# A change to a kernel

A Trainium2 kernel in raw Bass. Each change is traced through the code before it is run; then its result is given, and at the end why.

## The inputs

From the reference program:

~~~python
D_MODEL = 1024
BATCH = 1
SEQ = 256
DEPTH = 2
CHUNK = 64
Q_BLOCK = 128
N_MIXERS = 2
EPS = 1e-6
A_HEADS = 8
A_LAT = 128
IDX_HEADS = 8
IDX_DIM = 64
TOPK_MAX = 256
A_Q_COLS = A_HEADS * A_LAT
A_IN_COLS = A_Q_COLS + A_LAT + IDX_HEADS * IDX_DIM + IDX_DIM + IDX_HEADS
B_HEADS = D_MODEL // 256
B_DK = D_MODEL // B_HEADS
B_DV = 2 * B_DK
B_IN_COLS = 2 * D_MODEL + 2 * (B_HEADS * B_DV)
ROPE_BASE = 10000.0
D_FF = 2816
CONV_W = 3
N_A = (DEPTH + N_MIXERS - 1) // N_MIXERS
N_B = DEPTH // N_MIXERS
DEPTH_2 = 1
D_INNER = 2 * D_MODEL
SSD_HEAD_DIM = 64
SSD_HEADS = D_INNER // SSD_HEAD_DIM
SSD_GROUPS = 4
SSD_HEADS_PER_GROUP = SSD_HEADS // SSD_GROUPS
SSD_STATE = 128
CONV_WIDTH = 4
CHUNK_2 = 128
XBC_WIDTH = D_INNER + 2 * SSD_GROUPS * SSD_STATE
DT_MIN = 0.001
DT_MAX = 0.1
POOL_WINDOWS = (2, 4, 8, 16)
POOL_GROUPS = len(POOL_WINDOWS)
POOL_WIDTH = D_MODEL
POOL_GROUP_WIDTH = POOL_WIDTH // POOL_GROUPS
N_BRANCHES = 2
D_FF_2 = 4 * D_MODEL
N_MOD = 6
NORM_EPS = 1e-5
def setup_inputs(seed=0):
    out = dict(first_inputs(seed))
    for name, value in second_inputs(seed + 1).items():
        if name != "x":
            out[name + "_2"] = value
    return out
def setup_inputs(seed=0):
    import zlib
    import numpy as np
    out = dict(_drawn_inputs(seed))
    spreads = {}
    factors = {'a_q_g': 8.0,
     'a_k_g': 7.49,
     'b_out_g': 5.631,
     'f_conv_b': 4.674,
     'b_ada_2': 3.62,
     'norm_mix_w_2': 2.911,
     'conv_b_2': 36.677,
     'd_skip_2': 156.948,
     'ssd_norm_w_2': 5.224,
     'norm_mlp_w_2': 3.694}
    for name, (base, spread) in spreads.items():
        noise = np.random.default_rng([zlib.crc32(name.encode()), seed]).standard_normal(out[name].shape)
        drawn = base * np.exp(spread * noise) if base else spread * noise
        out[name] = __import__('jax').numpy.asarray(drawn.astype(out[name].dtype))
    for name, factor in factors.items():
        out[name] = (out[name] * factor).astype(out[name].dtype)
    return out
~~~

## The kernel

This version passes the check below. Parts that the changes do not touch are left out, as marked.

~~~python
from contextlib import ExitStack
import numpy as np
import concourse.bass as bass
from concourse import mybir
F32 = mybir.dt.float32
F32R = mybir.dt.float32r
BF16 = mybir.dt.bfloat16
ALU = mybir.AluOpType
ACT = mybir.ActivationFunctionType
AX = mybir.AxisListType
P = 128
SEQ, DM = 256, 1024
NT = DM // P
NB = SEQ // P
FF_PAIRS = 2816 // P
MLP_TILES = 4 * DM // P
# ... lines 17 to 19 left out
EPS_A, EPS_B = 1e-6, 1e-5
# ... lines 21 to 24 left out
RING = 6
SLAB = 8 * P
# ... lines 27 to 29 left out
S_B = S_FFN0 + 3 * FF_PAIRS
S_BOUT = S_B + 12 * HEADS_B
S_FFN1 = S_BOUT + 2 * NT
S_DT = S_FFN1 + 3 * FF_PAIRS
S_GRP = S_DT + 1
S_GATE = S_GRP + 12 * GROUPS
GATES_FIRST = 12
S_POOL = S_GATE + GATES_FIRST
S_MERGE = S_GATE + 2 * NT + 2
# ... lines 39 to 44 stand in the diff
    ("ffn0", 8 * FF_PAIRS), ("ffn1", 8 * FF_PAIRS), ("out_g", 16), ("b_ada", 48), ("mix_w", NT),
    ("grp", 38 * GROUPS), ("dt_bias", 1), ("a_log", 1), ("pool_scale", NT), ("mlp_w", NT), ("final_w", NT),
]
COL, PARAMS = {}, 0
for _name, _w in _widths:
    COL[_name] = PARAMS
    PARAMS += _w
_widths = [("ident", P), ("ones", P), ("halves", 2), ("dup", P), ("cos", SEQ), ("sin", SEQ), ("decay", HEADS_B * SEEN),
           ("admit", SEEN), ("tri", SEEN), ("ramp", 4 * 16)]
# ... lines 54 to 57 left out
def val(base, it=None, step=0):
    return base if it is None else it * step + base
class Steps:
    def __init__(self, eng, sem):
        self.eng, self.sem, self.n, self.it, self.per = eng, sem, 0, None, 0
# ... lines 63 to 67 left out
        self.it, self.per, self.start = it, per, self.n
    def leave(self, turns):
        assert self.n - self.start == self.per, (self.n - self.start, self.per)
        self.n, self.it, self.per = self.start + self.per * turns, None, 0
def build(nc, x, stream, ada, c_rows, params, consts, out):
    ctx = ExitStack()
    with ctx:
# ... lines 75 to 78 left out
        w_raw = sb("w_raw", [P, RING, SLAB])
        w_hi = sb("w_hi", [P, RING, SLAB], F32R)
        w_lo = sb("w_lo", [P, RING, SLAB], F32R)
# ... lines 82 to 84 left out
        b_hi, b_lo = b_both[:, :, 0], b_both[:, :, 1]
        n_both, n_hi, n_lo = b_both[:, NT:2 * NT], b_hi[:, NT:2 * NT], b_lo[:, NT:2 * NT]
# ... lines 87 to 91 left out
        sq = sb("sq", [P, NT, SEQ])
# ... lines 93 to 95 left out
        rs_var, rs_root, rs_t = (sb(f"rs_{n}", [P, 24]) for n in ("var", "root", "t"))
# ... lines 97 to 100 left out
        eps_cols = {EPS_A: eps_col[:, 0:1], EPS_B: eps_col[:, 1:2]}
# ... lines 102 to 104 left out
        ps = ctx.enter_context(nc.psum_tensor("ps", [P, 8, 512], F32))
        top = [0]
        def area(*shape):
            n = int(np.prod(shape))
            piece = arena[:, top[0]:top[0] + n]
            top[0] += n
            assert top[0] <= ARENA, top[0]
            names = " ".join(f"d{i}" for i in range(len(shape)))
            if len(shape) == 1:
                return piece
            return piece.rearrange(f"p ({names}) -> p {names}", **{f"d{i}": s for i, s in enumerate(shape)})
# ... lines 116 to 121 left out
        w_landed = [sem(f"w_landed{i}") for i in range(RING)]
        w_hi_ready, w_lo_ready = sem("w_hi_ready"), sem("w_lo_ready")
        w_used = sem("w_used")
# ... lines 125 to 128 left out
        var_ready, root_ready = sem("var_ready"), sem("root_ready")
        diag_ready, spread_ready, inv_ready = sem("diag_ready"), sem("spread_ready"), sem("inv_ready")
        vec_step, act_step = sem("vec_step"), sem("act_step")
        down_done = sem("down_done")
        RS = [0, 5, 6, 11, 12, 17]
        RS_KEYS, RS_INDEX, RS_Q, RS_Q_LATE, RS_RET, RS_SSD, RS_FINAL = 1, 2, 3, 4, 7, 13, 18
        VARS = [RS[0], RS_KEYS, RS_INDEX, RS_Q, RS_Q_LATE, RS[2], RS_FINAL, RS_FINAL + 1]
# ... lines 136 to 144 left out
        def split_hi(act, s, it=None, ds=0):
            act.wait_ge(w_landed[s % RING], val(16 * (s // RING + 1), it, 16 * ds // RING))
            if s >= RING:
                act.wait_ge(w_used, val(s - RING + 1, it, ds))
            act.activation(w_hi[:, s % RING], w_raw[:, s % RING], ACT.Copy).then_inc(w_hi_ready, 1)
        def split_lo(dve, s, it=None, ds=0):
            dve.wait_ge(w_hi_ready, val(s + 1, it, ds))
            dve.tensor_tensor(w_lo[:, s % RING], w_raw[:, s % RING], w_hi[:, s % RING].bitcast(F32),
                              ALU.subtract).then_inc(w_lo_ready, 1)
        def slab_ready(pe, s, it=None, ds=0):
            pe.wait_ge(w_lo_ready, val(s + 1, it, ds))
        def mm3(pe, o, wh, wl, xh, xl, start, stop, shared=False):
            pe.matmul(o, wh, xh, start=start, stop=False, skip_group_check=shared)
            pe.matmul(o, wh, xl, start=False, stop=False, skip_group_check=shared)
            return pe.matmul(o, wl, xh, start=False, stop=stop, skip_group_check=shared)
        def slab_gemm(pe, s, o, hi, lo, it=None, ds=0, first=True, last=True, each=None):
# ... lines 161 to 167 left out
            mm.then_inc(w_used, 1)
        def two_slabs(pe, s, outs, hi, lo, each):
            slab_ready(pe, s + 1)
            for k in range(NT):
                each(k)
                t = slice(k * P, (k + 1) * P)
                for i, o in enumerate(outs):
                    n = (s + i) % RING
                    mm = mm3(pe, o, w_hi[:, n, t], w_lo[:, n, t], hi[:, k], lo[:, k], k == 0, k == NT - 1)
                    if k == NT - 1:
                        mm.then_inc(w_used, 1)
        def both_slab(pe, s, bank, both, it=None, ds=0, first=True, last=True):
# ... lines 180 to 184 left out
            mm.then_inc(w_used, 1)
        def down_slab(pe, s, hi, lo, first, last, it=None, ds=0, tiles=range(NT)):
            slab_ready(pe, s, it, ds)
            for m in tiles:
# ... lines 189 to 192 left out
                if last and m in (1, 3, 5):
                    mm.then_inc(down_done, 1)
            if m == NT - 1:
                mm.then_inc(w_used, 1)
# ... lines 197 to 211 left out
        def add_squares(dve, i, j, n, base):
            dve.wait_ge(sq_added, base)
            dve.tensor_tensor(sq[:, i:i + n].rearrange("p m t -> p (m t)"), sq[:, i:i + n].rearrange("p m t -> p (m t)"),
                              sq[:, j:j + n].rearrange("p m t -> p (m t)"), ALU.add).then_inc(sq_added, 1)
# ... lines 216 to 226 left out
        def add_four(dve, n, per, it):
            for i, width in enumerate((2, 1)):
                dve.wait_ge(sq_added, val(n + i, it, per))
                dve.tensor_tensor(sq[:, 0:width].rearrange("p m t -> p (m t)"), sq[:, 0:width].rearrange("p m t -> p (m t)"),
                                  sq[:, width:2 * width].rearrange("p m t -> p (m t)"), ALU.add).then_inc(sq_added, 1)
# ... lines 232 to 241 left out
        def act_root(act, r, n):
            act.wait_ge(var_ready, VARS.index(r) + 1)
            act.activation(rs_root[:, 0:n], rs_var[:, 0:n], ACT.Abs_reciprocal_sqrt).then_inc(root_ready, 1)
        def rsqrt(dve, step, r, n, o, done=None):
            dve.wait_ge(root_ready, r + 1)
            step(dve.scalar_tensor_tensor(out=rs_t[:, 0:n], in0=rs_root[:, 0:n], scalar=-0.5, in1=rs_root[:, 0:n],
                                          op0=ALU.mult, op1=ALU.mult))
            step(dve.tensor_tensor(rs_t[:, 0:n], rs_t[:, 0:n], rs_var[:, 0:n], ALU.mult))
            ins = dve.scalar_tensor_tensor(out=o, in0=rs_t[:, 0:n], scalar=1.5, in1=rs_root[:, 0:n],
                                           op0=ALU.add, op1=ALU.mult)
            if done:
                ins.then_inc(done, 1)
            else:
                step(ins)
        def row_root(act, r, sums, at, bank, n, eps, it=None):
            act.wait_ge(sums, at)
            act.activation(row_y, ps[:, bank, 0:SEQ], ACT.Abs_reciprocal_sqrt, bias=eps_cols[eps], scale=1.0 / n).then_inc(root_ready, 1)
        def row_inv(dve, step, r, bank, n, eps, o, done, it=None):
            dve.wait_ge(root_ready, val(r + 1, it, 1))
            step(dve.scalar_tensor_tensor(out=row_t, in0=row_y, scalar=-0.5 / n, in1=row_y, op0=ALU.mult, op1=ALU.mult))
            step(dve.scalar_tensor_tensor(out=row_t, in0=ps[:, bank, 0:SEQ], scalar=n * eps, in1=row_t, op0=ALU.add, op1=ALU.mult))
            dve.scalar_tensor_tensor(out=o, in0=row_t, scalar=1.5, in1=row_y, op0=ALU.add, op1=ALU.mult).then_inc(done, 1)
        def load_root_table(act, v):
            act.activation(table_probe[:, v:v + 1], ones[:, 0:1], ACT.Abs_reciprocal_sqrt).then_inc(act_step, 1)
        def act_inv(act, v):
            act_root(act, RS[v], NB)
            act.wait_ge(spread_ready, 1)
            act.activation(inv[:, :], ps[:, sum_bank(v), SEQ:2 * SEQ], ACT.Copy).then_inc(inv_ready, 1)
# ... lines 270 to 273 left out
        def vec_inv(dve, step, v, eps):
            dve.wait_ge(sum_ready, v + 1)
            dve.tensor_scalar(rs_var[:, 0:NB], token_sums(sum_bank(v)), 1.0 / DM, eps, ALU.mult, ALU.add).then_inc(var_ready, 1)
# ... lines 277 to 279 left out
        def act_prep_pair(act, v, j, g):
            for m in (2 * j, 2 * j + 1):
                if g:
                    act.wait_ge(res_ready, NT * v + m + 1)
                    act.activation(a_hi[:, m], res[:, m], ACT.Copy, scale=pcol(g, m)).then_inc(a_hi_ready, 1)
            act.wait_ge(res_ready, NT * v + 2 * j + 2)
            act.activation(sq[:, 2 * j:2 * j + 2], res[:, 2 * j:2 * j + 2], ACT.Square).then_inc(sq_ready, 2)
        def act_prep(act, v, m, g):
            act.wait_ge(res_ready, NT * v + m + 1)
            act.activation(a_hi[:, m], res[:, m], ACT.Copy, scale=pcol(g, m)).then_inc(a_hi_ready, 1)
            square(act, v, m)
        def square(act, v, m):
            act.wait_ge(res_ready, NT * v + m + 1)
            act.activation(sq[:, m], res[:, m], ACT.Square).then_inc(sq_ready, 1)
# ... lines 294 to 297 left out
        def hi_ahead(act, s, it=None, ds=0):
            if s < SLABS:
                split_hi(act, s, it, ds)
        def lo_ahead(dve, s, it=None, ds=0):
            if s < SLABS:
                split_lo(dve, s, it, ds)
# ... lines 304 to 319 left out
        def out_vec(dve, s0, per, v, g, first_dot):
            for m in range(NT):
# ... lines 322 to 324 left out
                dve.wait_ge(w_used, s0 + per * (m + 1))
                dve.tensor_tensor(res[:, m], res[:, m], ps[:, 4 + (m + 2) % 4, 0:SEQ], ALU.add).then_inc(res_ready, 1)
# ... lines 327 to 348 left out
        def dot(dve, i, o, it=None, loads=0):
            dve.wait_ge(ada_landed[DOT_BUF[i]], val(16 * DOT_LOAD[i], it, 16 * loads))
            dve.tensor_tensor_reduce(ada_raw[:, DOT_BUF[i]], ada_raw[:, DOT_BUF[i]], cond_row, 1.0, 0.0,
                                     ALU.mult, ALU.add, o).then_inc(dot_done, 1)
# ... lines 353 to 533 left out
        def attention_act(act):
# ... lines 535 to 537 left out
            act.activation(table_probe[:, 0:1], eps_col[:, 0:1], ACT.Abs_reciprocal_sqrt).then_inc(act_step, 1)
            act.wait_ge(par_in, 16)
            def high(m):
                act.wait_ge(turned, m // 2 + 1)
                act.activation(a_hi[:, m], x_part(m), ACT.Copy, scale=pcol("mix_g0", m)).then_inc(a_hi_ready, 1)
            def squares(j):
                act.wait_ge(res_ready, 2 * X_PAIRS.index(j) + 2)
                act.activation(sq[:, 2 * j:2 * j + 2], res[:, 2 * j:2 * j + 2], ACT.Square).then_inc(sq_ready, 2)
            def square_and_copy(n):
                act.wait_ge(w_used, n + 1)
                o = ps[:, in_bank(n), 0:SEQ]
                if n == 1:
                    act.activation(key_squares[0:IDX_DIM, 1], o[0:IDX_DIM], ACT.Square).then_inc(key_sq, 1)
                elif n < 6:
                    act.activation(key_squares[:, n], o, ACT.Square).then_inc(key_sq, 1)
                else:
                    if n == 6:
                        act.wait_ge(sum_ready, 1)
                    act.activation(sq[:, n - 6], o, ACT.Square).then_inc(q_sq, 1)
                tile = [c_f, kw_f][n] if n < 2 else qi_f[:, n - 2] if n < 6 else q_f[:, n - 6]
                act.activation(tile, o, ACT.Copy).then_inc(a_out_f, 1)
# ... lines 559 to 593 left out
            act.activation(ki_dup, ps[:, 3, 0:SEQ], ACT.Copy).then_inc(dup_ready, 1)
# ... lines 595 to 613 left out
            def exps(h):
# ... lines 615 to 617 left out
                for b in range(NB):
                    act.activation(prob[:, h % 2, q_part[b]], logit[:, h % 2, q_part[b]], ACT.Exp, bias=low[:, h % 2, b:b + 1],
                                   scale=q_scale[:, b, h:h + 1], accum_out=mass[:, h % 2, b:b + 1]).then_inc(exp_ready, 1)
            def turned_copy(h):
# ... lines 622 to 624 left out
                act.activation(prob_t[:, h % 2], ps[:, 6, 0:SEEN], ACT.Copy).then_inc(prob_t_ready, 1)
            def out_hi(h):
                act.wait_ge(o_ready, h + 1)
                act.activation(b_hi[:, h], ps[:, 7, 0:SEQ], ACT.Copy).then_inc(o_hi_ready, 1)
# ... lines 629 to 806 left out
        f = {n: sem(f"ffn_{n}") for n in ("up_out", "tap", "conv", "gate", "glu", "hi", "operand")}
# ... lines 808 to 844 left out
        def ffn_act(act, L, s0, v, next_gain):
# ... lines 846 to 848 left out
            def tap(p, half, it=None):
# ... lines 850 to 852 left out
                act.activation(conv[:, p % 2, half], up[:, p % 2, half], ACT.Identity, bias=prm(p, 6 + half, it),
                               scale=prm(p, 3 * half + 2, it)).then_inc(f["tap"], 1)
# ... lines 855 to 906 left out
                dve.tensor_tensor(up[:, p % 2, half], ps[:, 6 - 2 * (p % 2) + half, 0:SEQ], inv[:, :], ALU.mult).then_inc(f["up_out"], 1)
# ... lines 908 to 1111 left out
        def retention_vec(dve, step):
# ... lines 1113 to 1121 left out
            def head(h, it=None):
# ... lines 1123 to 1156 left out
                def y_lo(e):
                    dve.wait_ge(y_hi, per_head(e + 1, 4, h, it))
                    o = slice(e, e + 1) if it is None else bass.ds(it * 4 + 4 * h + e, 1)
                    dve.tensor_tensor(b_lo[:, o].rearrange("p a t -> p (a t)"), y_b[:, e],
                                      b_hi[:, o].bitcast(F32).rearrange("p a t -> p (a t)"), ALU.subtract).then_inc(y_operand, 1)
# ... lines 1162 to 1189 left out
        def mod_act(act):
            def gain(m):
                act.wait_ge(res_ready, NT * 4 + m + 1)
                act.activation(gained[:, m], res[:, m], ACT.Copy, scale=eff_scale[:, 0, m:m + 1]).then_inc(gained_ready, 1)
# ... lines 1194 to 1199 left out
            for m in range(NT):
                act.wait_ge(scaled_ready, m + 1)
                act.activation(a_hi[:, m], gained[:, m], ACT.Identity, bias=mix_shift(m)).then_inc(a_hi_ready, 1)
        def mod_vec(dve, step):
# ... lines 1204 to 1210 left out
            def scale(m):
                dve.wait_ge(gained_ready, m + 1)
                dve.tensor_tensor(gained[:, m], gained[:, m], inv[:, :], ALU.mult).then_inc(scaled_ready, 1)
            def low(m):
                dve.wait_ge(a_hi_ready, NT * 4 + m + 1)
                dve.scalar_tensor_tensor(out=a_lo[:, m], in0=gained[:, m], scalar=mix_shift(m), in1=a_hi[:, m].bitcast(F32),
                                         op0=ALU.add, op1=ALU.subtract).then_inc(a_ready, 1)
# ... lines 1218 to 1271 left out
        def ssd_pe(pe):
# ... lines 1273 to 1298 left out
            def tail_sums(g, it):
                pe.wait_ge(sq_added, in_group(ADDED_SSD + 2, 2, g, it))
                pe.matmul(ps[:, 5, 0:SEQ], ones, sq[:, 0], start=True, stop=True).then_inc(ysum_ready, 1)
# ... lines 1302 to 1385 left out
            def pools():
                for a in range(2):
# ... lines 1388 to 1396 left out
                    mm.then_inc(w_used, 1)
# ... lines 1398 to 1430 left out
        def ssd_act(act):
            mod_act(act)
            act.activation(c_hi_wide[:, :, SEQ:SEQ + 2], mlp_shift, ACT.Copy).then_inc(shift_hi, 1)
# ... lines 1434 to 1436 left out
            def tail(j, g, it):
                if j == 1:
                    act.wait_ge(yz_ready, in_group(1, 1, g, it))
                    act.activation(sq[:, 0:4], z_s, ACT.Square).then_inc(ysq_ready, 1)
                if j == 3:
                    row_root(act, RS_SSD + g, ysum_ready, in_group(1, 1, g, it), 5, 512, EPS_B, it)
                if j == 6:
                    act.wait_ge(yn_ready, in_group(1, 1, g, it))
                    o = slice(4 * g, 4 * g + 4) if it is None else bass.ds(it * 4 + 4 * g, 4)
                    act.activation(b_hi[:, o], y_f, ACT.Copy).then_inc(yhi_ready, 1)
            def group(g, it=None):
# ... lines 1448 to 1450 left out
                def used(j):
                    act.wait_ge(w_used, val(S_GRP + GRP * g + j + 1, it, GRP))
# ... lines 1453 to 1455 left out
                def gaps(k):
                    for b in range(NB):
# ... lines 1458 to 1461 left out
                        act.activation(seen[k % 4][:, c], row, ACT.Relu, bias=cum_tok[:, b, h], scale=-1.0).then_inc(first_gaps, 1)
                def exps(k):
# ... lines 1464 to 1467 left out
                    act.activation(seen[k % 4], seen[k % 4], ACT.Exp, scale=-1.0 if k < 2 else 1.0).then_inc(exp_done, 1)
# ... lines 1469 to 1481 left out
                for j in range(GRP):
# ... lines 1483 to 1497 left out
                    if j < 6:
                        act.activation(cv[:, j], ps[:, j % 4, 0:SEQ], ACT.Identity, bias=prm(j, 4), scale=prm(j, 3)).then_inc(tap_done, 1)
                        if j == 0 and not g:
                            act.wait_ge(dt_x_ready, 2)
                            act.activation(dt_e, dt_e, ACT.Exp, scale=-1.0).then_inc(dt_e_ready, 1)
                    elif j < 10:
                        act.activation(z_s[:, j - 6], ps[:, j % 4, 0:SEQ], ACT.Copy).then_inc(z_done, 1)
                    else:
                        o = u_f[:, 2 * g + j - 10] if it is None else u_f[:, bass.ds(it * 2 + 2 * g + j - 10, 1)].rearrange("p a t -> p (a t)")
                        act.activation(o, ps[:, j % 4, 0:SEQ], ACT.Copy).then_inc(u_done, 1)
# ... lines 1508 to 1512 left out
            def pools():
                for a in range(2):
                    hi_ahead(act, S_POOL + a + 4)
                    act.wait_ge(w_used, S_POOL + a + 1)
                    for n in range(4):
                        act.activation(sq[:, 4 * a + n], ps[:, 4 + 2 * a + n // 2, (n % 2) * SEQ:(n % 2 + 1) * SEQ], ACT.Copy,
                                       scale=pcol("pool_scale", 4 * a + n)).then_inc(pw_ready, 1)
                    act.wait_ge(pw_ready, 4 * a + 4)
                    act.activation(c_hi[:, 4 * a:4 * a + 4], sq[:, 4 * a:4 * a + 4], ACT.Copy).then_inc(pw_hi, 1)
            for m in range(2 * NT):
# ... lines 1523 to 1526 left out
                act.wait_ge(w_used, gate_at(m) + 1)
# ... lines 1528 to 1530 left out
                if m - 1 in POOL_AT:
                    g = POOL_AT.index(m - 1)
                    act.wait_ge(pooled_ready, g + 1)
                    act.activation(c_hi[:, 2 * g:2 * g + 2], win_of(g), ACT.Copy).then_inc(pooled_hi, 1)
            def merge_tile(m, it=None):
                for n in range(3):
                    split_hi(act, S_MERGE + 3 * m + n + 4, it, 6)
                if m < NT - 1:
                    act.wait_ge(w_used, val(S_MERGE + 3 * m + 3, it, 6))
# ... lines 1540 to 1544 left out
                act.activation(o, merged[:, m % 2], ACT.Copy).then_inc(merged_hi, 1)
# ... lines 1546 to 1551 left out
            for m in range(NT):
                hi_ahead(act, S_WOUT + m + 4)
                act.wait_ge(res_ready, NT * 5 + m + 1)
                act.activation(c_hi[:, m], res[:, m], ACT.Copy, scale=eff_scale[:, 1, m:m + 1]).then_inc(a_hi_ready, 1)
# ... lines 1556 to 1558 left out
        def ssd_vec(dve, step):
# ... lines 1560 to 1562 left out
            dve.wait_ge(w_used, S_DT + 1)
            dve.tensor_scalar(dt_x[h], ps[h, 4, 0:SEQ], pcol("dt_bias", 0, SSD_HEADS), None, ALU.add).then_inc(dt_x_ready, 1)
# ... lines 1565 to 1573 left out
            def softplus():
# ... lines 1575 to 1585 left out
                dve.scalar_tensor_tensor(out=dt, in0=dt_s, scalar=0.0, in1=dt, op0=ALU.max, op1=ALU.add).then_inc(dt_x_ready, 1)
# ... lines 1587 to 1597 left out
            def tail(j, g, it):
# ... lines 1599 to 1614 left out
                if j == 7:
                    dve.wait_ge(yhi_ready, in_group(1, 1, g, it))
                    o = slice(4 * g, 4 * g + 4) if it is None else bass.ds(it * 4 + 4 * g, 4)
                    dve.tensor_tensor(b_lo[:, o], y_f, b_hi[:, o].bitcast(F32), ALU.subtract).then_inc(yssd_ready, 1)
# ... lines 1619 to 1691 left out
            step(dve.memset(sq[:, NT - 1], 1.0))
            def pool(g):
                u = u_f[:, 2 * g:2 * g + 2]
                cur = u
                if g == GROUPS - 1:
                    w = 2 ** (g + 1)
                    cur, running = win[g % 2], win[(g + 1) % 2]
                    for t in range(2):
                        ins = dve.tensor_tensor_scan(running[:, t], sq[:, NT - 1], u[:, t], 0.0, ALU.mult, ALU.add)
# ... lines 1701 to 1703 left out
                else:
                    for i in range(g + 1):
                        nxt = win[i % 2]
                        dve.tensor_copy(nxt[:, :, 0:2 ** i], cur[:, :, 0:2 ** i])
                        step(dve.tensor_tensor(nxt[:, :, 2 ** i:SEQ], cur[:, :, 2 ** i:SEQ], cur[:, :, 0:SEQ - 2 ** i], ALU.add))
# ... lines 1709 to 1718 left out
            def pools():
                for a in range(2):
                    lo_ahead(dve, S_POOL + a + 3)
                    dve.wait_ge(pw_hi, a + 1)
                    dve.tensor_tensor(c_lo[:, 4 * a:4 * a + 4], sq[:, 4 * a:4 * a + 4], c_hi[:, 4 * a:4 * a + 4].bitcast(F32),
                                      ALU.subtract).then_inc(pw_operand, 4)
            for m in range(2 * NT):
# ... lines 1726 to 1730 left out
                if m:
                    lo_ahead(dve, gate_at(m) + 3)
# ... lines 1733 to 1736 left out
            def merge_tile(m, it=None):
# ... lines 1738 to 1741 left out
                if m < NT - 1:
                    dve.wait_ge(low_parts, val(m + 1, it, 2))
                    for n in range(2):
                        ins = dve.tensor_tensor(part[:, u, n], ps[:, 2 * u + n, 0:SEQ], low_part[:, u, n], ALU.add)
# ... lines 1746 to 1749 left out
                else:
                    dve.wait_ge(w_used, S_MERGE + 3 * m + 3)
# ... lines 1752 to 1755 left out
                dve.tensor_tensor(merged[:, u], part[:, u, 0], part[:, u, 1], ALU.add).then_inc(merged_ready, 1)
# ... lines 1757 to 1770 left out
            for m in range(NT):
                dve.wait_ge(w_used, S_WOUT + m + 1)
                dve.scalar_tensor_tensor(out=res[:, m], in0=ps[:, 4 + (m + 2) % 4, 0:SEQ], scalar=mod[:, 2 * NT + m:2 * NT + m + 1], in1=res[:, m],
                                         op0=ALU.mult, op1=ALU.add).then_inc(res_ready, 1)
                if m < NT - 1:
                    lo_ahead(dve, S_WOUT + m + 3)
                lower(m)
                if m:
                    add_tile(dve, 5, m - 1)
            add_tile(dve, 5, NT - 1)
            lo_ahead(dve, S_WOUT + NT + 2)
        top[0] = 0
        up_m, relu, hidden = area(3, SEQ), area(3, SEQ), area(3, SEQ)
# ... lines 1784 to 1821 stand in the diff
                    mm = pe.transpose(ps[:, r, m * P:(m + 1) * P], res[:, 4 * half + m, b * P:(b + 1) * P], ident)
                mm.then_inc(turned, 1)
            pe.wait_ge(shift_ready, 1)
            pe.wait_ge(res_ready, 6 * NT - 1)
            up_tile(0, each=ready(a_ready, 5 * NT)(pe))
            sum_added(pe, 5)
            for r in range(4):
                turn_res(r)
            up_tile(1)
            up_tile(2)
            pe.wait_ge(res_tok_ready, 4)
            down(0)
            for n in (1, 2):
                up_tile(n + 2)
                down(n)
            with pe.Fori(0, MLP_TURNS - 1) as it:
# ... lines 1838 to 1854 stand in the diff
                if n >= 3:
                    act.wait_ge(hidden_ready, val(n - 2, it, 3))
# ... lines 1857 to 1878 stand in the diff
                for n in range(5, 8):
# ... lines 1880 to 1899 stand in the diff
                dve.tensor_copy(up_shift[:, n % 3:n % 3 + 1], ps[:, 4 + n % 3, SEQ:SEQ + 1]).then_inc(up_out, 1)
            def hidden_of(n, it=None):
                dve.wait_ge(relu_ready, val(n + 1, it, 3))
                if n >= 3:
                    dve.wait_ge(hidden_operand, val(n - 2, it, 3))
                dve.tensor_tensor(hidden[:, n % 3], relu[:, n % 3], relu[:, n % 3], ALU.mult).then_inc(hidden_ready, 1)
            def low(n, it=None):
# ... lines 1907 to 1921 stand in the diff
                for n in range(5, 8):
# ... lines 1923 to 1953 stand in the diff
            sp.dma_start(con[:, 0:P], consts[:, 0:P]).then_inc(small_in, 16)
            x_rows = x.rearrange("(b p) d -> p b d", p=P)
            sp.dma_start(x_tok[:, :, 0:DM // 2], x_rows[:, :, 0:DM // 2]).then_inc(x_in, 16)
            sp.dma_start(x_tok[:, :, DM // 2:DM], x_rows[:, :, DM // 2:DM]).then_inc(x_in_2, 16)
            def source(s):
# ... lines 1959 to 1964 stand in the diff
                if s >= RING:
                    sp.wait_ge(w_lo_ready, val(s - RING + 1, it, ds))
                src = stream[source(s)] if it is None else stream[bass.ds(it * ds + source(s), 1)].rearrange("a p n -> (a p) n")
                sp.dma_start(w_raw[:, slot], src).then_inc(w_landed[slot], 16)
            def load_range(a, b):
                turns = (b - a) // RING
                if turns > 1:
                    with sp.Fori(0, turns) as it:
                        for u in range(RING):
                            load(a + u, it, RING)
                    a += turns * RING
# ... lines 1976 to 1978 left out
            sp.wait_ge(x_in_2, 16)
            load(1)
            sp.dma_start(con[:, P:CC["cos"]], consts[:, P:CC["cos"]]).then_inc(ones_in, 16)
            load_range(2, RING)
            load_range(RING, RING + 2)
            sp.dma_start(const("admit", SEEN), consts[:, CC["admit"]:CC["tri"]]).then_inc(admit_in, 16)
            load_range(RING + 2, S_AOUT)
            sp.dma_start(con[:, CC["cos"]:CC["admit"]], consts[:, CC["cos"]:CC["admit"]]).then_inc(tables_in, 16)
            sp.dma_start(con[:, CC["tri"]:CONSTS], consts[:, CC["tri"]:CONSTS]).then_inc(tables_in, 16)
            sp.dma_start(par[:, COL["ffn0"]:PARAMS], params[:, COL["ffn0"]:PARAMS]).then_inc(par_in_2, 16)
            for h in range(HEADS_A):
                slot = (S_AOUT + h) % RING
                sp.wait_ge(w_lo_ready, S_AOUT + h - RING + 1)
                sp.dma_start(w_raw[:, slot].rearrange("p (m n) -> p m n", m=NT),
                             stream[S_AOUT:S_AOUT + NT, :, h * P:(h + 1) * P].rearrange("m p n -> p m n")).then_inc(w_landed[slot], 16)
# ... lines 1994 to 2006 stand in the diff
            ffn_pe(pe, 0, S_FFN0, 1)
            retention_pe(pe)
            ffn_pe(pe, 1, S_FFN1, 3)
            ssd_pe(pe)
            mlp_pe(pe)
        @block.scalar
        def _(act):
            attention_act(act)
            ffn_act(act, 0, S_FFN0, 1, "mix_g1")
# ... lines 2016 to 2020 left out
        def _(pool):
# ... lines 2022 to 2035 left out
            pool.dma_start(gate_row, row_cols[0:1].broadcast_to((P, DM))).then_inc(rows_landed, 16)
            pool.dma_start(final_row, row_cols[1:2].broadcast_to((P, DM))).then_inc(rows_landed, 16)
# ... lines 2038 to 2056 left out
def _stream(a):
# ... lines 2058 to 2060 left out
    pad = np.zeros((DM, P - IDX_DIM - HEADS_A), w.dtype)
    out += [_tiles(np.concatenate([c, ki, wi, pad, qi, q], axis=1)), _tiles(a["a_w_out"][0])]
    def ffn(i):
        up, down = a["f_w_up"][i], _rows(a["f_w_down"][i])
        pairs = _mix(_tiles(up[:, :2816]), _tiles(up[:, 2816:]))
        for p in range(FF_PAIRS):
            out.append(pairs[2 * p:2 * p + 2])
            if p:
                out.append(down[p - 1:p])
        out.append(down[-1:])
    ffn(0)
    w = a["b_w_in"][0]
    for h in range(HEADS_B):
        out += [_tiles(w[:, 256 * h:256 * (h + 1)]), _tiles(w[:, DM + 256 * h:DM + 256 * (h + 1)]),
                _wide(w[:, 2 * DM + 512 * h:2 * DM + 512 * (h + 1)]), _tiles(w[:, 4 * DM + 512 * h:4 * DM + 512 * (h + 1)])]
    out.append(_tiles(a["b_w_out"][0]))
    ffn(1)
    z, xs, b, c, dt, u, gates = np.split(a["w_in_2"][0], [2048, 4096, 4608, 5120, 5152, 6176], axis=1)
    out.append(_tiles(np.concatenate([dt, np.zeros((DM, P - SSD_HEADS), dt.dtype)], axis=1)))
    for g in range(GROUPS):
        out.append(_tiles(np.concatenate([
# ... lines 2082 to 2085 left out
    out.append(gates[:GATES_FIRST])
    out.append(a["pool_w_2"][0].reshape(2, 2, 2, P, 2, P).transpose(0, 3, 1, 4, 2, 5).reshape(2, P, SLAB))
    out.append(gates[GATES_FIRST:])
# ... lines 2089 to 2091 left out
    out.append(_tiles(a["w_out_2"][0]))
    up, down = _tiles(a["w_up_2"][0]), _rows(a["w_down_2"][0])
    out.append(up[:2])
    for j in range(2, MLP_TILES):
        out += [up[j:j + 1], down[j - 2:j - 1]]
    out.append(down[-2:])
    out = np.concatenate(out)
    assert out.shape[0] == SLABS, out.shape
# ... lines 2100 to 2174 left out
~~~

## The check

Each version is built for the chip and then run in the instruction-level simulator with its race detector on. The run must end, and the outputs must be finite and agree with the reference within bounds. A version can fail by a data race, a semaphore race, a deadlock, NaN or inf, wrong values, a read of memory that it has not written, or a refusal by the build. The simulator fills memory that was never written with NaN and refuses most reads of bytes that still belong to an earlier tile.

## Change 1, to the kernel above

~~~diff
--- before.py
+++ after.py
@@ -39,6 +39,7 @@
 S_WOUT = S_MERGE + 3 * NT
 S_MLP = S_WOUT + NT
 SLABS = S_MLP + 2 * MLP_TILES
+MLP_END = SLABS - 10
 ADA_TILES = 6 * NT
 _widths = [
     ("mix_g0", NT), ("ffn_g0", NT), ("mix_g1", NT), ("ffn_g1", NT), ("q_g", 1), ("k_g", 1), ("iq_g", 1), ("ik_g", 1),
@@ -1784,38 +1785,39 @@
         up_shift = area(4)
         gate_row, final_row = area(DM), area(DM)
         res_tok, result = area(NB, DM), area(NB, DM)
-        sq_sum, inv_end = area(NB, 2), area(NB)
+        sq_sum, inv_end, var_rest = area(5), area(NB), area(2)
+        sq_tok = sq[:, :].rearrange("p m t -> p (m t)").rearrange("p (b d) -> p b d", b=NB)
         row_cols = nc.dram_tensor("row_cols", (2, DM), F32, kind="Internal").ap()
         up_out, relu_ready, hidden_ready, hidden_hi, hidden_operand = (
             sem(n) for n in ("up_out", "relu_ready", "hidden_ready", "hidden_hi", "hidden_operand"))
         res_tok_ready, summed, end_sq, end_inv, end_scaled = (sem(n) for n in ("res_tok_ready", "summed", "end_sq", "end_inv", "end_scaled"))
         half_0_ready, half_1_ready, stored = sem("half_0_ready"), sem("half_1_ready"), sem("stored")
         X_TURNS, ROWS_STORED, ROWS_LANDED = NT // 2, 16, 16 * GROUPS
-        MLP_TURNS = (MLP_TILES - 5) // 3
+        LAST = 6
+        MLP_TURNS = (MLP_TILES - LAST) // 3
+        PIECES = [(0, 0, 512), (0, 512, 1024), (1, 0, 512), (1, 512, 768), (1, 768, 1024)]
         def up_at(n):
-            return S_MLP + (n if n < 2 else 2 * n - 2)
+            return S_MLP + (n if n < 2 else 2 * n - 2 if n < MLP_TILES - 4 else MLP_TILES - 6 + n)
         def down_at(n):
-            return S_MLP + (2 * n + 3 if n < MLP_TILES - 2 else MLP_TILES + n)
+            return S_MLP + (2 * n + 3 if n < MLP_TILES - LAST else MLP_TILES + n)
+        def down_sums(b, c0, c1):
+            return ps[:, 7 if c0 == 768 else 2 * b + c0 // 512, 0:c1 - c0]
         def tile_of(n):
-            return 3 if n == MLP_TILES - 1 else n % 3
+            return n % 3 if n < MLP_TILES - 3 else n - MLP_TILES + LAST
         def mlp_pe(pe):
             def up_tile(n, it=None, each=None):
                 slab_gemm(pe, up_at(n), ps[:, 4 + n % 3, 0:SEQ + 2], c_hi_wide, c_lo_wide, it, 6, each=each)
-            def down_block(n, b, it=None):
+            def down_piece(n, b, c0, c1):
                 s, t, o = down_at(n), slice(b * P, (b + 1) * P), tile_of(n)
-                for half in range(2):
-                    w = slice(512 * half, 512 * half + 512)
-                    mm = mm3(pe, ps[:, 2 * b + half, :], b_hi[:, o, t], b_lo[:, o, t], w_hi[:, s % RING, w], w_lo[:, s % RING, w],
-                             n == 0, n == MLP_TILES - 1)
-                    if n == MLP_TILES - 1 and (b, half) != (NB - 1, 1):
-                        mm.then_inc(down_done, 1)
-                if b == NB - 1:
-                    mm.then_inc(w_used, 1)
+                w = slice(c0, c1)
+                return mm3(pe, down_sums(b, c0, c1), b_hi[:, o, t], b_lo[:, o, t], w_hi[:, s % RING, w], w_lo[:, s % RING, w],
+                           n == 0, n == MLP_TILES - 1)
             def down(n, it=None):
                 pe.wait_ge(hidden_operand, val(n + 1, it, 3))
                 slab_ready(pe, down_at(n), it, 6)
-                for b in range(NB):
-                    down_block(n, b, it)
+                for piece in PIECES:
+                    mm = down_piece(n, *piece)
+                mm.then_inc(w_used, 1)
             def turn_res(r):
                 b, half = r // 2, r % 2
                 for m in range(4):
@@ -1838,17 +1840,25 @@
                 for n in range(3, 6):
                     up_tile(n + 2, it)
                     down(n, it)
-            for n in range(3 * MLP_TURNS, MLP_TILES - 4):
+            for n in range(3 * MLP_TURNS, MLP_TILES - LAST):
                 up_tile(n + 2)
                 down(n)
-            up_tile(MLP_TILES - 2)
-            up_tile(MLP_TILES - 1)
             for n in range(MLP_TILES - 4, MLP_TILES):
+                pe.wait_ge(up_out, n - 2)
+                up_tile(n)
+            for n in range(MLP_TILES - LAST, MLP_TILES):
                 pe.wait_ge(hidden_operand, n + 1)
                 slab_ready(pe, down_at(n))
-                down_block(n, 0)
-            for n in range(MLP_TILES - 4, MLP_TILES):
-                down_block(n, 1)
+                for piece in PIECES[:2]:
+                    mm = down_piece(n, *piece)
+                    if n == MLP_TILES - 1:
+                        mm.then_inc(down_done, 1)
+            for piece in PIECES[2:4]:
+                for n in range(MLP_TILES - LAST, MLP_TILES):
+                    mm = down_piece(n, *piece)
+                mm.then_inc(down_done, 1)
+            for n in range(MLP_TILES - LAST, MLP_TILES):
+                down_piece(n, *PIECES[4]).then_inc(w_used, 1)
         def mlp_act(act):
             def relu_of(n, it=None):
                 act.wait_ge(up_out, val(n + 1, it, 3))
@@ -1857,22 +1867,25 @@
                 act.activation(relu[:, n % 3], up_m[:, n % 3], ACT.Relu, bias=up_shift[:, n % 3:n % 3 + 1]).then_inc(relu_ready, 1)
             def high(n, it=None):
                 act.wait_ge(hidden_ready, val(n + 1, it, 3))
-                if 3 <= n < MLP_TILES - 1:
+                if 3 <= n < MLP_TILES - 3:
                     act.wait_ge(w_used, val(down_at(n - 3) + 1, it, 6))
                 act.activation(b_hi[:, tile_of(n)], hidden[:, n % 3], ACT.Copy).then_inc(hidden_hi, 1)
             def res_copy(r):
                 act.wait_ge(turned, X_TURNS + r + 1)
                 act.activation(res_tok[:, r // 2, 512 * (r % 2):512 * (r % 2) + 512], ps[:, r, :], ACT.Copy).then_inc(res_tok_ready, 1)
             def tile(n, it=None):
-                hi_ahead(act, up_at(n) + 4, it, 6)
+                ahead = 2 * n - 2 if n < MLP_TILES - 3 else MLP_TILES - 5 + n
+                hi_ahead(act, S_MLP + ahead + 4 if n >= 2 else up_at(n) + 4, it, 6)
                 if n == 0:
                     norm_root(act, 5, EPS_B)
                     for r in range(4):
                         res_copy(r)
                 relu_of(n, it)
-                if n >= 2:
-                    hi_ahead(act, down_at(n - 2) + 4, it, 6)
+                if 2 <= n < MLP_TILES - 3:
+                    hi_ahead(act, S_MLP + ahead + 5, it, 6)
                 high(n, it)
+                if n == MLP_TILES - 1:
+                    hi_ahead(act, SLABS - 1)
             for n in range(5):
                 tile(n)
             with act.Fori(0, MLP_TURNS - 1) as it:
@@ -1880,20 +1893,28 @@
                     tile(n, it)
             for n in range(2 + 3 * MLP_TURNS, MLP_TILES):
                 tile(n)
-            def end_square(b, half):
-                act.wait_ge(summed, 2 * b + half + 1)
-                act.activation(sq[:, 4 * b + 2 * half:4 * b + 2 * half + 2].rearrange("p m t -> p (m t)"), res_tok[:, b, 512 * half:512 * half + 512],
-                               ACT.Square, accum_out=sq_sum[:, b, half:half + 1]).then_inc(end_sq, 1)
-            for b in range(NB):
-                end_square(b, 0)
-                end_square(b, 1)
-                act_root(act, RS_FINAL + b, 1)
-                act.wait_ge(end_scaled, b + 1)
-                act.wait_ge(end_inv, b + 1)
-                act.activation(result[:, b, 0:512], result[:, b, 0:512], ACT.Copy, scale=inv_end[:, b:b + 1]).then_inc(half_0_ready, 1)
+            def end_square(i):
+                b, c0, c1 = PIECES[i]
+                act.wait_ge(summed, i + 1)
+                act.activation(sq_tok[:, b, c0:c1], res_tok[:, b, c0:c1], ACT.Square, accum_out=sq_sum[:, i:i + 1]).then_inc(end_sq, 1)
+            def end_scale(b, c0, c1):
+                act.activation(result[:, b, c0:c1], result[:, b, c0:c1], ACT.Copy, scale=inv_end[:, b:b + 1]).then_inc(half_0_ready, 1)
+            end_square(0)
+            end_square(1)
+            act_root(act, RS_FINAL, 1)
+            act.wait_ge(end_scaled, 1)
+            act.wait_ge(end_inv, 1)
+            end_scale(0, 0, 512)
+            end_square(2)
+            act.wait_ge(var_ready, len(VARS))
+            act.activation(rs_root[:, 0:1], sq_sum[:, 4:5], ACT.Abs_reciprocal_sqrt, bias=var_rest[:, 1:2], scale=1.0 / DM).then_inc(root_ready, 1)
+            act.wait_ge(end_scaled, 2)
+            act.wait_ge(end_inv, 2)
+            end_scale(1, 0, 256)
+            end_scale(1, 256, 512)
         def mlp_vec(dve, step):
             def evict(n, it=None):
-                dve.wait_ge(w_used, val(up_at(n) + (n < MLP_TILES - 1), it, 6))
+                dve.wait_ge(w_used, val(up_at(n) + 1, it, 6))
                 if n >= 3:
                     dve.wait_ge(relu_ready, val(n - 2, it, 3))
                 dve.tensor_tensor(up_m[:, n % 3], ps[:, 4 + n % 3, 0:SEQ], inv[:, :], ALU.mult)
@@ -1907,15 +1928,18 @@
                 dve.wait_ge(hidden_hi, val(n + 1, it, 3))
                 dve.tensor_tensor(b_lo[:, tile_of(n)], hidden[:, n % 3], b_hi[:, tile_of(n)].bitcast(F32), ALU.subtract).then_inc(hidden_operand, 1)
             def tile(n, it=None):
-                lo_ahead(dve, up_at(n) + 3, it, 6)
+                if n < MLP_TILES - 3:
+                    lo_ahead(dve, S_MLP + 2 * n + 1 if n >= 2 else up_at(n) + 3, it, 6)
                 if n == 0:
                     norm_inv(dve, step, 5, EPS_B)
                     dve.wait_ge(inv_ready, 5)
                 evict(n, it)
-                if n >= 2:
-                    lo_ahead(dve, down_at(n - 2) + 3, it, 6)
+                if 2 <= n < MLP_TILES - 3:
+                    lo_ahead(dve, S_MLP + 2 * n + 2, it, 6)
                 hidden_of(n, it)
                 low(n, it)
+                if n == MLP_TILES - 3 or n == MLP_TILES - 2:
+                    lo_ahead(dve, S_MLP + MLP_TILES - 2 + n)
             for n in range(5):
                 tile(n)
             with dve.Fori(0, MLP_TURNS - 1) as it:
@@ -1923,31 +1947,54 @@
                     tile(n, it)
             for n in range(2 + 3 * MLP_TURNS, MLP_TILES):
                 tile(n)
+            for n in range(3):
+                lo_ahead(dve, SLABS - 3 + n)
             dve.wait_ge(rows_landed, ROWS_LANDED + 32)
             dve.wait_ge(res_tok_ready, 4)
-            def end_sum(b, half):
-                w = slice(512 * half, 512 * half + 512)
-                if (b, half) == (NB - 1, 1):
+            def end_sum(i):
+                b, c0, c1 = PIECES[i]
+                if i == 4:
                     dve.wait_ge(w_used, SLABS)
                 else:
-                    dve.wait_ge(down_done, 3 * 3 + 2 * b + half + 1)
-                step(dve.tensor_tensor(result[:, b, w], ps[:, 2 * b + half, :], gate_row[:, w], ALU.mult))
-                dve.tensor_tensor(res_tok[:, b, w], res_tok[:, b, w], result[:, b, w], ALU.add).then_inc(summed, 1)
-            def end_var(b):
-                dve.wait_ge(end_sq, 2 * b + 2)
-                step(dve.tensor_tensor(rs_t[:, 0:1], sq_sum[:, b, 0:1], sq_sum[:, b, 1:2], ALU.add))
-                dve.tensor_scalar(rs_var[:, 0:1], rs_t[:, 0:1], 1.0 / DM, EPS_B, ALU.mult, ALU.add).then_inc(var_ready, 1)
-            for b in range(NB):
-                end_sum(b, 0)
-                end_sum(b, 1)
+                    dve.wait_ge(down_done, 3 * 3 + i + 1)
+                step(dve.tensor_tensor(result[:, b, c0:c1], down_sums(b, c0, c1), gate_row[:, c0:c1], ALU.mult))
+                dve.tensor_tensor(res_tok[:, b, c0:c1], res_tok[:, b, c0:c1], result[:, b, c0:c1], ALU.add).then_inc(summed, 1)
+            def end_weigh(b):
                 dve.wait_ge(summed, 2 * b + 1)
                 dve.tensor_tensor(result[:, b, 0:512], res_tok[:, b, 0:512], final_row[:, 0:512], ALU.mult).then_inc(end_scaled, 1)
-                end_var(b)
-                rsqrt(dve, step, RS_FINAL + b, 1, inv_end[:, b:b + 1], done=end_inv)
-                dve.wait_ge(end_inv, b + 1)
-                dve.wait_ge(summed, 2 * b + 2)
-                dve.scalar_tensor_tensor(out=result[:, b, 512:DM], in0=res_tok[:, b, 512:DM], scalar=inv_end[:, b:b + 1], in1=final_row[:, 512:DM],
+            def end_result(b, c0, c1):
+                dve.scalar_tensor_tensor(out=result[:, b, c0:c1], in0=res_tok[:, b, c0:c1], scalar=inv_end[:, b:b + 1], in1=final_row[:, c0:c1],
                                          op0=ALU.mult, op1=ALU.mult).then_inc(half_1_ready, 1)
+            def end_squares(i):
+                b, c0, c1 = PIECES[i]
+                dve.wait_ge(summed, i + 1)
+                return dve.tensor_tensor_reduce(sq_tok[:, b, c0:c1], res_tok[:, b, c0:c1], res_tok[:, b, c0:c1], 1.0, 0.0,
+                                                ALU.mult, ALU.add, sq_sum[:, i:i + 1])
+            end_sum(0)
+            end_sum(1)
+            end_weigh(0)
+            dve.wait_ge(end_sq, 2)
+            step(dve.tensor_tensor(rs_t[:, 0:1], sq_sum[:, 0:1], sq_sum[:, 1:2], ALU.add))
+            dve.tensor_scalar(rs_var[:, 0:1], rs_t[:, 0:1], 1.0 / DM, EPS_B, ALU.mult, ALU.add).then_inc(var_ready, 1)
+            rsqrt(dve, step, RS_FINAL, 1, inv_end[:, 0:1], done=end_inv)
+            dve.wait_ge(end_inv, 1)
+            dve.wait_ge(summed, 2)
+            end_result(0, 512, DM)
+            end_sum(2)
+            end_weigh(1)
+            dve.wait_ge(end_sq, 3)
+            step(dve.tensor_scalar(var_rest[:, 0:1], sq_sum[:, 2:3], 1.0 / DM, EPS_B, ALU.mult, ALU.add))
+            end_sum(3)
+            step(end_squares(3))
+            step(dve.scalar_tensor_tensor(out=var_rest[:, 1:2], in0=sq_sum[:, 3:4], scalar=1.0 / DM, in1=var_rest[:, 0:1], op0=ALU.mult, op1=ALU.add))
+            end_sum(4)
+            end_squares(4).then_inc(var_ready, 1)
+            dve.wait_ge(var_ready, len(VARS))
+            step(dve.scalar_tensor_tensor(out=rs_var[:, 0:1], in0=sq_sum[:, 4:5], scalar=1.0 / DM, in1=var_rest[:, 1:2], op0=ALU.mult, op1=ALU.add))
+            rsqrt(dve, step, RS_FINAL + 1, 1, inv_end[:, 1:2], done=end_inv)
+            dve.wait_ge(end_inv, 2)
+            end_result(1, 512, 768)
+            end_result(1, 768, DM)
         block = ctx.enter_context(nc.Block())
         @block.sync
         def _(sp):
@@ -1959,6 +2006,9 @@
                 for s0 in (S_FFN0, S_FFN1):
                     if 4 <= s - s0 < 3 * FF_PAIRS - 2:
                         return s - 2 if (s - s0 - 4) % 3 == 2 else s + 1
+                n = s - MLP_END
+                if 0 <= n < 7:
+                    return MLP_END + (2 * n if n < 4 else 2 * n - 7)
                 return s
             def load(s, it=None, ds=0):
                 slot = s % RING
@@ -1994,13 +2044,14 @@
             ends = [S_AOUT + NT]
             for s0 in (S_FFN0, S_FFN1):
                 ends += [s0 + 4, s0 + 3 * FF_PAIRS - 2]
+            ends.append(MLP_END)
             for a, b in zip(ends, ends[1:] + [SLABS]):
                 load_range(a, b)
-            for b, half, done, n in ((0, 0, half_0_ready, 1), (0, 1, half_1_ready, 1), (1, 1, half_1_ready, 2), (1, 0, half_0_ready, 2)):
+            for b, c0, c1, done, n in ((0, 0, 512, half_0_ready, 1), (0, 512, DM, half_1_ready, 1), (1, 0, 256, half_0_ready, 2),
+                                       (1, 512, 768, half_1_ready, 2), (1, 256, 512, half_0_ready, 3), (1, 768, DM, half_1_ready, 3)):
                 sp.wait_ge(done, n)
-                w = slice(512 * half, 512 * half + 512)
-                sp.dma_start(out[b * P:(b + 1) * P, w], result[:, b, w]).then_inc(stored, 16)
-            sp.wait_ge(stored, 16 * 2 * NB)
+                sp.dma_start(out[b * P:(b + 1) * P, c0:c1], result[:, b, c0:c1]).then_inc(stored, 16)
+            sp.wait_ge(stored, 16 * 6)
         @block.tensor
         def _(pe):
             attention_pe(pe)
~~~

### Trace

1. Hunks in order.
 - Constants: `MLP_END = SLABS - 10`.
 - MLP set-up: `sq_sum` becomes 5 columns and `var_rest` is new (arena). `sq_tok` views `sq`. `LAST = 6`, `PIECES`, `up_at`, `down_at`, `down_sums` (adds PSUM bank 7) and `tile_of` are new or changed.
 - `mlp_pe`: five pieces per down tile, up tiles 28 to 31 issued early behind `up_out`, and a new tail on `down_done` and `w_used`.
 - `mlp_act`: split schedule, `high`, end squares, scaling, second root.
 - `mlp_vec`: split schedule, `evict` count, end sums and variance.
 - Sync queue: `source` permutation, a range boundary, six stores.

2. Slab map. `MLP_TILES` is 32, so `SLABS` is S+64 and `MLP_END` is S+54, with S = `S_MLP`. `up_at`: 0→0, 1→1, 2→2, 27→52, 28..31→54..57. `down_at`: 0→3, 25→53, 26..31→58..63. The packed stream holds up j at 2j-2 and down j-2 at 2j-1, so 54..63 are up28, d26, up29, d27, up30, d28, up31, d29, d30, d31. `source` for n=0..3 gives 54, 56, 58, 60 (up28..31). For n=4..6 it gives 55, 57, 59 (d26..28). Slabs 61 to 63 stay. The map agrees. The last range has ten slabs, so `turns` is 1 and no `Fori` touches the permutation. The earlier range's loop uses bases well below `MLP_END`, where `source` is linear.

3. Loop counts. `MLP_TURNS` is 26//3 = 8, so each `Fori` makes 7 turns. PE does n=3..23 in the loop, then 24 and 25 (up26, up27), then up28..31, then down 26..31. ACT and DVE do 0..4, 5..25, then 26..31. No tile is skipped, and the loop bases never reach the special branches.

4. Does ACT split high parts in order? Entry: `S_WOUT + m + 4` with m=7 ends at S+3. Tile 0 does 4, tile 1 does 5, tile 2 does 6 and 7, tile 28 does 58 and 59. Tiles 29, 30, 31 do 60, 61, 62, and after `high(31)` comes 63. DVE enters at S+2. Tile 0 does 3, tile 1 does 4, tile 2 does 5 and 6, tile 28 does 57 and 58. After `low(29)` it does 59, after `low(30)` 60, and then 61, 62, 63. Both sequences are contiguous, so the shared counts name the right slabs.

5. Can that schedule hang? The split of s needs `w_used` ≥ s-5.
 - 58 needs up27, and 59 needs down25. Down25 needs only `hidden_operand` 26 and low slab 53, both from tiles up to 25.
 - 60, 61, 62, 63 need up28..31. Those need low slabs 54 (DVE tile 26), 55 and 56 (tile 27) and 57 (tile 28), so no tile feeds itself. Low 57 needs high 57, done in ACT tile 27.
 - The new `pe.wait_ge(up_out, n - 2)` asks 26..29, that is evictions 25..28. Up31 waits for evict(28), which of up28..31 needs up28 only.
 - Down31 waits on low slab 63, after DVE tile 31, whose `evict(31)` needs `w_used` S+58, given by up31.
 - Slabs 58..63 fill six distinct ring slots and are held until the tail; nothing is loaded after them.
 
 No cycle appears.

6. Up banks. `ps[:, 4 + n % 3]` for n=28 is bank 5, last holding tile 25. `up_out` ≥ 26 is incremented on `tensor_copy` after the `tensor_tensor` that reads the same bank. Is the first read certainly over? The sum read is followed on the same DVE by tile 25's `hidden_of` and `low`, but only the copy carries `up_out`. For n=28, PE has passed down25, which waited on `hidden_operand` 26. For n=29, 30, 31 the order rests on `up_out` alone: evict(26..28). The Trainium skill states that the VectorE queue is strict FIFO and that an operation does not start until the previous one's pipeline has emptied (its DRAIN passage). It warns that this is no visibility fence for a read-after-write. The case here is an earlier read followed by a later instruction's completion, with no data passed between the two DVE instructions. The FIFO and start rule order that read, so the question closes.

7. Operand tiles. `tile_of` for 26..31 is 2, 0, 1, 3, 4, 5: distinct. `high(28)` waits for down25, the last reader of tile 1; 26 and 27 wait for down23 and down24. Tiles 3 to 5 were last read by PE in the preceding block; before them ACT has waited on `w_used` counts from up28 and later, and matmuls complete in program order. `low` follows `hidden_hi`. Closed.

8. Down banks. Pieces use banks 0, 1, 2, 3 columns 0:256, and 7 columns 0:256. One accumulation group per bank means `start` on n=0 cannot clear another group. The Trainium skill's PSUM rule that two groups open at once in one bank and quadrant cannot both use `start` (`first_mm`) is kept. Who used bank 7 before? The output projection put m=1 and m=5 there; the eviction into `res` precedes the norm. If `sum_bank(5)` (not printed) were bank 7, its readers are norm 5 on ACT and DVE. Down(0) waits `hidden_operand` 1, after `dve.wait_ge(inv_ready, 5)`, so those readers are ordered too. Banks 0 to 3 keep `res_tok_ready` 4.

9. Completion counts. Pieces 0 and 1 at n=31 and pieces 2 and 3 after their inner loops make four `down_done` increments in order. DVE asks 10, 11, 12, 13 for i=0..3. Piece 4 gives six `w_used`, reaching `SLABS`, the i=4 wait. While DVE reads one bank, PE writes only later pieces' banks. No collision.

10. First final block. DVE: sum 0, sum 1, weigh 0, wait `end_sq` 2, `var_ready` 7 (`VARS.index(18)` is 6). ACT: squares 0 and 1 on `summed` 1 and 2, root 19, then `end_scaled` 1, `end_inv` 1, scale. `rsqrt` waits `root_ready` 19. Counts meet. `end_weigh(0)` overwrites the temporary in `result` only after `summed` 1, when the add has read it. The second weigh waits `summed` 3, which is piece (1, 0, 512): right.

11. Second final block. `var_rest[:, 0:1]` = sq2/DM + eps after `end_sq` 3. `var_rest[:, 1:2]` adds sq3/DM, both inputs behind `step`. `end_squares(4).then_inc(var_ready, 1)` makes 8 = `len(VARS)`. ACT reads `sq_sum[:, 4:5]` and the bias after that wait. DVE waits 8 too before forming `rs_var`. Could `rs_root` be overwritten while the first `rsqrt` reads it? ACT passed `end_inv` 1, set by its last reader. Could `rs_var` be overwritten under ACT's first root? DVE passed `root_ready` 19. The second root does not read `rs_var`. The arithmetic gives the full mean plus one eps.

12. New operands. `tensor_tensor_reduce` has the argument order of the existing `dot`, all in SBUF. `sq_tok` is 2 by 1024 of `sq`'s 2048 columns; ACT writes row 0 and 1:0:512, DVE 512:1024, disjoint. Old `sq` readers precede norm 5's result. The ACT bias is a `[P, 1]` fp32 column. The arena grows by 3 columns (12 bytes); `ARENA` is not printed, so that total cannot be formed.

13. Stores. `half_0_ready` reaches 3 (0:512, then 1:0:256 and 1:256:512) and `half_1_ready` 3 (0:512:1024, 1:512:768, 1:768:1024). The six waits match the slices in increment order, cover the output once, and the final wait is for the full 96.

14. Weighing. No count, order or value fault was found. The riskiest new access is the held last six slabs with up tiles pulled ahead of their downs. It is closed by `pe.wait_ge(up_out, n - 2)` together with the contiguous splits of step 4. The unprinted arena limit and `step` body leave some doubt. The forecast is a pass.

Verdict before the run: it passes the check (chance of passing: 87 in 100).

### Result

The version passed the check. It also gave the right result on a Trainium2 chip.

## Why change 1 passed

A near version deadlocked:

~~~text
DeadlockException: Deadlock detected!
simulate(): machine quiescent with 41 timeline(s) still parked — deadlock:
  core 0 I-11787: parked on SemWait { wait: SyncWait { sync_type: semaphore, id: 110, ant_name: Some("w_hi_ready"), wait_mode: sem_ge_imm, wait_value: Some(372), wait_reg: None }, receive_overhead_ns: 7 }
  core 0 I-11931: parked on SemWait { wait: SyncWait { sync_type: semaphore, id: 96, ant_name: Some("barrier_Pool_Activation_PE_DVE_SP_gather"), wait_mode: sem_ge_imm, wait_value: Some(4), wait_reg: None }, receive_overhead_ns: 8 }
[cut]
~~~

From that version to this one (the hunks that bear on the fault; 4 others are left out):

~~~diff
--- before.py
+++ after.py
@@ -2043,5 +2045,6 @@
             for s0 in (S_FFN0, S_FFN1):
                 ends += [s0 + 4, s0 + 3 * FF_PAIRS - 2]
-            for a, b in zip(ends, ends[1:] + [MLP_END, SLABS]):
+            ends.append(MLP_END)
+            for a, b in zip(ends, ends[1:] + [SLABS]):
                 load_range(a, b)
             for b, c0, c1, done, n in ((0, 0, 512, half_0_ready, 1), (0, 512, DM, half_1_ready, 1), (1, 0, 256, half_0_ready, 2),
~~~

The easiest place to break is the slab loading: six of the last ten slabs change places in `source`, and the ten need a range of their own. `ends.append(MLP_END)` with `zip(ends, ends[1:] + [SLABS])` keeps it right, since the last pair is (`MLP_END`, `SLABS`), 371 to 381.

The near version wrote `zip(ends, ends[1:] + [MLP_END, SLABS])`. Python's `zip` stops with the shorter list, `ends`, so its last pair ended at `MLP_END` and slabs 371 to 380 were never loaded.

The message fits. The printed sizes give `S_MLP` 317, `SLABS` 381, `MLP_END` 371. `split_lo` waits for `w_hi_ready` at s + 1, so a parked value of 372 is slab 371, the first one not loaded. I-11787 is likely that DVE wait. ACT likely waits on `w_landed` for the same slab; the printed part does not show it.

The deciding rule comes from the code and the language. The near version's other differences are in hunks left out here, among them the shared bank 3 for the last two pieces and the absent `pe.wait_ge(up_out, n - 2)`; the message names neither, and both lie behind slab 371, which was never loaded, so the run does not judge these two. By the Trainium skill's bank-collision rule a PE write beside a DVE read of bank 3 is a hazard; not run. `down_sums` now gives the last piece bank 7.

The trace in hindsight. The forecast was right. Step 2 decided it with "The last range has ten slabs", though without tracing the `zip`; step 14 ranked the held last six slabs and the early up tiles as the riskiest, not the load range.

Step 5, "both from tiles up to 25": `hidden_operand` 26 is from tile 25, but low slab 53 is DVE tile 26's first `lo_ahead` (2·26+1). No cycle results.

Step 6, "For n=29, 30, 31 the order rests on `up_out` alone": low slabs 55 and 56 follow evict(26) and evict(27) on the DVE queue, so only n=31 rests on it; low 57 precedes evict(28). Its drain claim omits the skill's warning that an operation not held starts earlier.

The result settles the arena doubt of step 12 and the unprinted `step` body; bank use in step 8 rested partly on the unprinted `sum_bank`.

To carry over. When a change splits a load range by adding a boundary, write out the last pairs that the `zip` yields and check that they reach the final slab count, since `zip` silently drops the longer list's tail.
